# A change to a kernel

A Trainium2 kernel in Tile. Each change is traced through the code before it is run; then its result is given, and at the end why.

## The inputs

From the reference program:

~~~python
D_MODEL = 1024
BATCH = 1
SEQ = 512
DEPTH = 2
N_META = 16
CHUNK = 64
PAD = CHUNK - N_META
N_MIXERS = 2
RMS_EPS = 1e-6
RET_HEADS = 4
RET_DK = 256
RET_DV = 512
RET_QK = RET_HEADS * RET_DK
RET_V = RET_HEADS * RET_DV
RET_IN = 2 * RET_QK + 2 * RET_V
ROPE_BASE = 10000.0
DN_HEADS = 8
DN_DK = 128
DN_DV = 256
DN_QK = DN_HEADS * DN_DK
DN_V = DN_HEADS * DN_DV
DN_CONV_CH = 2 * DN_QK + DN_V
DN_IN = DN_CONV_CH + DN_V + 2 * DN_HEADS
CONV_K = 4
FFN_HIDDEN = ((8 * D_MODEL + 3 * 256 - 1) // (3 * 256)) * 256
N_RET_LAYERS = (DEPTH + 1) // 2
N_DN_LAYERS = DEPTH // 2
kernel_name = "hybrid_retention_gated_deltanet_meta"
_drawn_inputs = setup_inputs
def setup_inputs(seed: int = 0) -> dict:
    key = jax.random.key(seed)
    ks = jax.random.split(key, 20)
    f32 = jnp.float32
    nrm = lambda k, shape, fan_in: jax.random.normal(k, shape, f32) * (fan_in ** -0.5)
    gain = lambda k, shape: 1.0 + 0.02 * jax.random.normal(k, shape, f32)
    dt = jnp.exp(jax.random.uniform(ks[9], (N_DN_LAYERS, DN_HEADS), f32)
                 * (math.log(0.1) - math.log(0.001)) + math.log(0.001))
    return {
        "x": jax.random.normal(ks[0], (BATCH, SEQ, D_MODEL), f32),
        "meta_tokens": jax.random.normal(ks[1], (N_META, D_MODEL), f32),
        "mix_norm_w": gain(ks[2], (DEPTH, D_MODEL)),
        "ffn_norm_w": gain(ks[3], (DEPTH, D_MODEL)),
        "ret_w_in": nrm(ks[4], (N_RET_LAYERS, D_MODEL, RET_IN), D_MODEL),
        "ret_gn_w": gain(ks[5], (N_RET_LAYERS, RET_DV)),
        "ret_w_out": nrm(ks[6], (N_RET_LAYERS, RET_V, D_MODEL), RET_V),
        "dn_w_in": nrm(ks[7], (N_DN_LAYERS, D_MODEL, DN_IN), D_MODEL),
        "dn_conv_w": nrm(ks[8], (N_DN_LAYERS, CONV_K, DN_CONV_CH), CONV_K),
        "dn_a_log": jnp.log(jax.random.uniform(ks[10], (N_DN_LAYERS, DN_HEADS), f32, 1.0, 16.0)),
        "dn_dt_bias": dt + jnp.log(-jnp.expm1(-dt)),
        "dn_norm_w": gain(ks[11], (N_DN_LAYERS, DN_DV)),
        "dn_w_out": nrm(ks[12], (N_DN_LAYERS, DN_V, D_MODEL), DN_V),
        "ffn_w_gate": nrm(ks[13], (DEPTH, D_MODEL, FFN_HIDDEN), D_MODEL),
        "ffn_w_up": nrm(ks[14], (DEPTH, D_MODEL, FFN_HIDDEN), D_MODEL),
        "ffn_w_down": nrm(ks[15], (DEPTH, FFN_HIDDEN, D_MODEL), FFN_HIDDEN),
        "final_norm_w": gain(ks[16], (D_MODEL,)),
    }
def setup_inputs(seed=0):
    import zlib
    import numpy as np
    out = dict(_drawn_inputs(seed))
    spreads = {}
    factors = {'ffn_norm_w': 3.005, 'ret_gn_w': 3.975, 'dn_norm_w': 6.46, 'final_norm_w': 2.86}
    for name, (base, spread) in spreads.items():
        noise = np.random.default_rng([zlib.crc32(name.encode()), seed]).standard_normal(out[name].shape)
        drawn = base * np.exp(spread * noise) if base else spread * noise
        out[name] = __import__('jax').numpy.asarray(drawn.astype(out[name].dtype))
    for name, factor in factors.items():
        out[name] = (out[name] * factor).astype(out[name].dtype)
    return out
~~~

## The kernel

This version passes the check below. Parts that the changes do not touch are left out, as marked.

~~~python
import heapq
from contextlib import ExitStack
import concourse.bass as bass
import concourse.tile as tile
from concourse import mybir
from concourse._compat import with_exitstack
F32 = mybir.dt.float32
F32R = mybir.dt.float32r
AF = mybir.ActivationFunctionType
ALU = mybir.AluOpType
PSUM = bass.MemoryType.PSUM
P = 128
D = 1024
KT = D // P
NM = 16
NT = 512
T = NM + NT
HH = T // 2
EPS = 1e-6
RH = 4
DH = 8
# ... lines 22 to 34 left out
GATED = 10
RELOAD = 8
PLAIN = 4
OWN = 2
TO_ATTEND = 7
# ... lines 40 to 50 stand in the diff
    def __init__(self, ctx, tc, a):
        self.ctx, self.tc, self.nc, self.a = ctx, tc, tc.nc, a
        self.n = 0
        self.now, self.queued = 0, []
    def spawn(self, gen, delay=0):
        heapq.heappush(self.queued, (self.now + delay, self.nm(""), gen))
        return gen
    def run_next(self):
        due, _, gen = heapq.heappop(self.queued)
        self.now = max(self.now, due)
        for delay in gen:
            self.spawn(gen, delay)
            break
    def tick(self, n=1):
        until = self.now + n
        while self.queued and self.queued[0][0] <= until:
            self.run_next()
        self.now = until
    def flush(self, done=None):
        while self.queued and not (done and done()):
# ... lines 71 to 78 left out
    def pool(self, ctx, name, bufs, space=None):
        kw = {} if space is None else {"space": space}
        return ctx.enter_context(self.tc.tile_pool(name=name, bufs=bufs, **kw))
    def t(self, pool, shape, tag, dt=F32, bufs=None):
        kw = {} if bufs is None else {"bufs": bufs}
        return pool.tile(shape, dt, tag=tag, name=self.nm(tag), **kw)
    def psum_g(self):
        return self.t(self.psg, [P, 2, 512], "g")
    def psum_m(self):
        return self.t(self.psm, [P, 512], "m")
    def setup(self):
# ... lines 90 to 103 left out
        for half in range(2):
            c = slice(half * 512, half * 512 + 512)
            nc.sync.dma_start(self.h[:, half, :], a["hT"][half])
            nc.sync.dma_start(self.first_w[0][:, c], a["w_ret"][0, 0, 0, :, c])
        for _ in range(4):
            ps = self.psum_m()
# ... lines 110 to 115 left out
        self.ident = self.const("ident", [P, P], nc.gpsimd)
        self.mhalf = self.t(self.cp, [P, 1], "mhalf")
        nc.gpsimd.memset(self.mhalf, -0.5)
    def const(self, name, shape, eng):
        c = self.t(self.cp, shape, name)
        eng.dma_start(c, self.a[name])
        return c
    def late_consts(self):
# ... lines 124 to 127 left out
        self.later = self.const("later", [P, P], nc.gpsimd)
# ... lines 129 to 132 left out
    def load_w(self, src, n=1024, raw=None):
        nc = self.nc
        parts = [slice(0, n)]
# ... lines 136 to 138 left out
        else:
            parts = [slice(0, n // 2), slice(n // 2, n)]
        hi = self.t(self.wp, [P, 1024], "whi", F32R)
        lo = self.t(self.wp, [P, 1024], "wlo", F32R)
        for c in parts:
            nc.scalar.copy(hi[:, c], raw[:, c])
            nc.vector.tensor_tensor(lo[:, c], raw[:, c], hi[:, c].bitcast(F32), op=ALU.subtract)
        return hi, lo
    def raw_w(self):
        return self.t(self.wp, [P, 1024], "wraw", bufs=RAW)
# ... lines 149 to 155 left out
    def forms(self, st, fp, lo, hw, temp=None, pause=None):
# ... lines 157 to 162 left out
        for k0 in (0, 2):
# ... lines 164 to 169 left out
            def block(dst, n, k0=k0):
                kb, half = 4 * (int(n[0]) - 1) + k0, int(n[1]) - 1
                cs = slice(lo + half * hw, lo + half * hw + hw)
# ... lines 173 to 205 left out
    def hidden_forms(self, src, hw, tile_, pause):
# ... lines 207 to 211 left out
        for k0 in (0, 2):
            a, b = (
                self.t(self.tp, [P, T], "ra", bufs=4)[:, : 2 * hw].rearrange("p (a b) -> p a b", a=2) for _ in range(2)
# ... lines 215 to 241 left out
    def quad_fetch(self, q, n):
        q[n] = self.t(self.wp, [P, 1024], "wraw", bufs=RAW)
# ... lines 244 to 259 left out
    def quad(self, q, forms, hw, rows, following=None, onto=False, by_token=False):
# ... lines 261 to 265 left out
        xs, zs = x[:, :, :hw], z[:, :, :hw]
        nq = None if following is None else {"w": following, "parts": []}
        def add(dst, ps, op=ALU.add):
# ... lines 269 to 330 left out
    def strassen(self, raw, st, sp, hw, out):
# ... lines 332 to 334 left out
        xs, zs = x[:, :, :hw], z[:, :, :hw]
# ... lines 336 to 433 left out
        nc.scalar.activation(hi, hs, AF.Copy, scale=g)
# ... lines 435 to 467 left out
        nc.gpsimd.tensor_tensor(rc, rc, self.mhalf.to_broadcast([P, 5]), op=ALU.pow)
# ... lines 469 to 527 left out
    def ret_scores(self, rp, dp, hd, q, k, km, out):
        nc, a = self.nc, self.a
        dm = self.t(dp, [P, T], "dm")
        nc.sync.dma_start(dm[:96], a["decm"][:, hd, :])
        dr = self.t(dp, [P, T], "dr")[:, :NT]
# ... lines 533 to 551 left out
        def meta(c0, c1):
# ... lines 553 to 576 left out
        yield from self.together([(i, g) for i, g in enumerate((meta(NM, T), meta(0, NM), *map(tile_, range(4))))])
    def ret_values(self, rows, v3):
# ... lines 579 to 592 left out
        def meta():
# ... lines 594 to 601 left out
    def ret_attend(self, v3, sc, oraw, out):
# ... lines 603 to 607 left out
        def meta():
# ... lines 609 to 620 left out
        def tile_(v):
            vs = slice(v * P, (v + 1) * P)
# ... lines 623 to 636 left out
    def retention(self, st, ctx, nxt):
# ... lines 638 to 640 left out
        dr = self.pool(ctx, "retdram", 1, bass.MemoryType.DRAM)
# ... lines 642 to 644 left out
        d_sg = [self.t(dr, [P, 4, T], f"d_sg{hd}") for hd in range(3)]
# ... lines 646 to 666 left out
        rows = self.spawn(begin(), 8)
# ... lines 668 to 670 left out
        def plain(hd, kind, row, ws=None):
# ... lines 672 to 697 left out
        for hd in range(2):
            for row in range(2):
                for i, p in enumerate(plain(hd, G, row)):
                    sg = self.t(self.tp, [P, T], "ra", bufs=4)
# ... lines 702 to 728 left out
        def turn(rows, first=None):
# ... lines 730 to 747 left out
        def head(hd, rows, made=None, first=None):
# ... lines 749 to 760 left out
        def gated(hd, raw, sg, dst=None):
# ... lines 762 to 866 left out
        def norms():
# ... lines 868 to 879 left out
    def ffn_hidden(self, layer, st, lo, fp, up, name):
# ... lines 881 to 889 left out
        for jp in range(PLAIN // 2):
            raw = self.ffn_quad(a["w_gu"][layer, jp], up)
            w = {n: self.split_w(raw[n]) for n in (("11", "12") if jp == 0 else ("11", "12", "21", "22"))}
            for row in range(2):
# ... lines 894 to 906 left out
                if j == 0:
# ... lines 908 to 911 left out
                    plain = self.spawn(self.forms(st, up, lo, hw), 1)
# ... lines 913 to 916 left out
                tt = [self.t(self.tp, [P, T], "ra", bufs=4)[:, :nn] for _ in range(2)]
# ... lines 918 to 928 left out
        for jp in range(PLAIN // 2, FT // 2):
            raw = self.ffn_quad(a["w_gu"][layer, jp], up)
            def out(row, half, gate, u, jp=jp):
                j = 2 * jp + row - PLAIN
                cs = slice(half * hw, half * hw + hw)
# ... lines 934 to 936 left out
                nc.scalar.activation(s, gate, AF.Silu, scale=-1.0 if row else 1.0)
# ... lines 938 to 947 left out
    def hidden_parts(self, dp, hid, nn):
# ... lines 949 to 958 left out
        def form(name):
            return held.pop() if held else self.t(dp, [P, 4, hw], name, F32R)
        made = self.hidden_forms((late[:, 0:4], late[:, 4:8]), hw, form, DOWN_FORM)
        forms = next(made)
        return parts, forms, self.spawn(made, 1)
    def ffn0(self, st, ctx, nxt):
# ... lines 965 to 972 left out
        def plain(m):
            p = self.psum_g()
            for k0 in (0, nk // 2):
                w = self.load_w(a["w_d0"][m, :, k0 * P : (k0 + nk // 2) * P], nk // 2 * P)
                for i in range(nk // 2):
                    k = k0 + i
                    ws = slice(i * P, (i + 1) * P)
                    self.mm3(
                        [p[:, 0, :HH], p[:, 1, :HH]],
                        (w[0][:, ws], w[1][:, ws]),
                        [(parts[k][0][:, c], parts[k][1][:, c]) for c in (slice(0, HH), slice(HH, T))],
# ... lines 984 to 992 left out
        for i in range(2):
            rows = self.blocks(self.h[:, 4 * i : 4 * i + 4, :])
            q = self.quad(q, forms, HH, rows, None if i else a["w_dq"][1], onto=True)
        nst = nxt()
        def norms():
# ... lines 998 to 1000 left out
        early = self.spawn(norms(), 4)
# ... lines 1002 to 1012 left out
    def conv_evac(self, p, rb, mt):
# ... lines 1014 to 1017 left out
        acc = self.t(self.tp, [P, T], "ra", bufs=4)
        cw = self.convw
        nc.scalar.activation(acc, pad[:, :T], AF.Copy, scale=cw[:, mt, 0:1])
# ... lines 1021 to 1026 left out
    def dn_gates(self, sp, x, rb):
# ... lines 1028 to 1036 left out
        wst = self.t(sp, [P, KT, 48], "zl", F32R, bufs=3)
# ... lines 1038 to 1040 left out
        nc.vector.tensor_copy(pick, self.ident[:48, :16])
        nc.vector.tensor_copy(pick[32:48], self.ident[32:48, 32:48])
# ... lines 1043 to 1053 left out
        ba = self.t(self.tp, [P, T], "ra", bufs=4)[:48]
        nc.vector.tensor_tensor(self.halves(ba), p[:48, :, :HH], self.halves(rb[:48, :]), op=ALU.mult)
        bm = self.t(self.tp, [P, 96], "am", bufs=1)
# ... lines 1057 to 1059 left out
        pt = self.psum_m()
        for ch in range(5):
            src = bm[:48] if ch == 0 else ba[:, NM + (ch - 1) * P : NM + ch * P]
            n = src.shape[1]
            nc.tensor.matmul(pt[:n, ch * 16 : ch * 16 + 16], src, pick, start=True, stop=True)
        tmp = self.t(sp, [P, 4 * P], "zh", bufs=3)
        bt = tmp[:, :80].rearrange("p (a b) -> p a b", b=16)
        ax, xa, e, z, z2, q = (
            tmp[:, 80 + 40 * i : 120 + 40 * i].rearrange("p (a b) -> p a b", b=DH) for i in range(6)
        )
        nc.gpsimd.memset(bt[:, 0, :], 0.0)
        nc.scalar.copy(bt[:96, 0, :], pt[:96, :16])
        nc.scalar.copy(bt[:, 1:, :], pt[:, 16:80].rearrange("p (a b) -> p a b", b=16))
        S = [P, 5, DH]
        beta = self.t(gp, S, "beta")
        nc.scalar.activation(beta, bt[:, :, :DH], AF.Exp, scale=-1.0)
        nc.vector.tensor_scalar(beta, beta, 1.0, None, op0=ALU.add)
        nc.vector.reciprocal(beta, beta)
        nc.vector.tensor_tensor(xa, bt[:, :, DH:], dtb.unsqueeze(1).to_broadcast(S), op=ALU.add)
        nc.vector.scalar_tensor_tensor(ax, xa, -1.0, xa, op0=ALU.mult, op1=ALU.max)
        nc.scalar.activation(e, ax, AF.Exp, scale=-1.0)
# ... lines 1081 to 1089 left out
        nc.scalar.activation(alog, alog, AF.Exp)
        g = self.t(gp, S, "g_")
        nc.vector.scalar_tensor_tensor(
            g, q, -1.0, alog.unsqueeze(1).to_broadcast(S), op0=ALU.mult, op1=ALU.mult
# ... lines 1094 to 1098 left out
        n5 = 5 * DH
        yield GATE_STEPS[1]
        pg = self.psum_m()
        nc.tensor.matmul(pg[:, :n5], self.tri, gf, start=True, stop=True)
        nc.scalar.activation(self.egam.rearrange("p a b -> p (a b)"), pg[:, :n5], AF.Exp)
# ... lines 1104 to 1109 stand in the diff
        for dst, mat, meta in ((self.eglast, self.ones, self.ones[:NM, :]), (self.ekw, self.later, later3)):
            pg = self.psum_m()
            mm = nc.tensor.matmul
            df = dst.rearrange("p a b -> p (a b)")
            mm(pg[:, :DH], meta, gf[:NM, :DH], start=True, stop=True)
            mm(pg[:, DH:n5], mat, gf[:, DH:], start=True, stop=True)
            nc.scalar.activation(df, pg[:, :n5], AF.Exp)
        self.decm0 = self.t(gp, [NM, DH, NM], "decm0")
        S = [NM, DH, NM]
        glm = self.t(sp, S, "rr")
        nc.vector.tensor_tensor(
            glm,
            self.later[:NM, :NM].unsqueeze(1).to_broadcast(S),
            g[:NM, 0, :].unsqueeze(2).to_broadcast(S),
# ... lines 1124 to 1126 left out
        pm = self.psum_m()
        for hd in range(DH):
            nc.tensor.matmul(
                pm[:NM, hd * NM : (hd + 1) * NM], glm[:, hd, :], self.tri[:NM, :NM], start=True, stop=True
            )
        nc.scalar.activation(
            self.decm0, pm[:NM, : DH * NM].rearrange("p (a b) -> p a b", b=NM), AF.Exp
        )
# ... lines 1135 to 1166 stand in the diff
                w = self.load_w(a["w_dqk"][hd, 1 - s])
                p = self.psum_g()
                self.gemm(p, w, x, range(KT))
            else:
                p = first.pop(0)
# ... lines 1172 to 1183 stand in the diff
        for c in range(4):
            nc.tensor.transpose(pt[:, c * P : (c + 1) * P], t_[:, NM + c * P : NM + (c + 1) * P], self.ident)
        eq = self.eq[:, hd, :]
        for c in range(4):
            jk = self.t(self.sp, [P, P], "rh")
            nc.scalar.activation(jk, pt[:, c * P : (c + 1) * P], AF.Square, accum_out=eq[:, c : c + 1])
        yield 1
        nc.vector.tensor_scalar(eq, eq, EPS, EPS * P, op0=ALU.add, op1=ALU.mult)
    def dn_attention(self, pool, hd, zh, zl, norms, gt):
        nc = self.nc
        while self.decays <= hd:
            next(gt)
        for n in norms:
# ... lines 1197 to 1204 stand in the diff
            jk = self.t(self.sp, [P, P], "rh")
            nc.vector.scalar_tensor_tensor(
# ... lines 1207 to 1213 stand in the diff
        ps = []
        for cp in range(2):
            yield 1
            ps.append(self.psum_m())
            for ci in range(2):
                c = 2 * cp + ci
                self.mm3(
                    [ps[cp][:, ci * 256 : ci * 256 + 256]],
                    (zh[:, c, 0, :], zl[:, c, 0, :]),
                    [tuple(z[:, c].rearrange("p a b -> p (a b)") for z in (zh, zl))],
# ... lines 1224 to 1232 left out
        for c in range(4):
            nc.vector.scalar_tensor_tensor(
                mp[:, c],
                ps[c // 2][:, c % 2 * 256 : c % 2 * 256 + 256].rearrange("p (a b) -> p a b", a=2),
                cc[:, c + 1 : c + 2],
                dec[:, c, :].unsqueeze(1).to_broadcast([P, 2, P]),
# ... lines 1239 to 1251 stand in the diff
        nc.vector.tensor_scalar(d, d, -1.0, None, op0=ALU.mult)
        nc.vector.memset(d.rearrange("p j i -> p (j i)")[:, :: n + 1], 1.0)
        for j in range(1, n - 1):
            r = n - 1 - j
            S = [np_, j, r]
            t_ = tmp[:np_, : j * r].rearrange("p (a b) -> p a b", a=j)
            nc.vector.tensor_tensor(
                t_,
                d[:, 0:j, j : j + 1].to_broadcast(S),
                d[:, j : j + 1, j + 1 :].to_broadcast(S),
                op=ALU.mult,
            )
            nc.vector.tensor_tensor(d[:, 0:j, j + 1 :], d[:, 0:j, j + 1 :], t_, op=ALU.add)
# ... lines 1265 to 1317 stand in the diff
        for b in range(2):
            bs = slice(32 * b, 32 * b + 32)
            nc.scalar.copy(u64[bs, :, bs], ut[bs])
        yield
        ph = self.psum_m()
# ... lines 1323 to 1332 left out
        nc.scalar.copy(h1, ph[:, :128].rearrange("p (c i) -> p c i", c=4))
        yield
        pu = self.psum_m()
        for c in range(4):
            cs = slice(c * 32, c * 32 + 32)
            for a0 in (0, 64):
                bs = slice(a0 + 32, a0 + 64)
                mm(pu[a0 : a0 + 32, cs], h1[bs, c, :], uc[bs, c, :], start=True, stop=True)
            mm(pu[32:64, cs], uc[32:64, c, :], h1[32:64, c, :], start=True, stop=True)
# ... lines 1342 to 1346 left out
        ph = self.psum_m()
# ... lines 1348 to 1350 left out
        nc.scalar.copy(h2[64:128], ph[64:128, :256].rearrange("p (c i) -> p c i", c=4))
        yield
        pu = self.psum_m()
# ... lines 1354 to 1356 left out
    def dn_values(self, hd, x, rb, sp):
        a = self.a
        va = []
        for i in range(2):
            w = self.load_w(a["w_dv"][hd, i])
            va.append(self.conv_silu(w, x, rb, 16 + 2 * hd + i))
        self.spawn(self.dn_by_token(hd, va, sp), VALUES)
    def dn_by_token(self, hd, va, sp):
        nc = self.nc
        vs = self.t(sp, [P, 4, 256], "vs", bufs=4)
        v0 = self.t(sp, [96, 256], "v0", F32R, bufs=4)
# ... lines 1368 to 1371 left out
        pt = self.psum_m()
        for i in range(2):
            nc.tensor.transpose(pt[:96, i * P : (i + 1) * P], vm[:, i, :], self.ident)
        nc.scalar.activation(v0, pt[:96, :256], AF.Copy, scale=irk[:96, 0:1])
        nc.vector.scalar_tensor_tensor(
            v0[32:64], pt[32:64, :256], irk[32:64, 0:1], v0[32:64].bitcast(F32), op0=ALU.mult, op1=ALU.subtract
        )
        for cp in range(2):
            yield 1
            pt = self.psum_m()
            for ci in range(2):
                c0 = NM + (2 * cp + ci) * P
                for i in range(2):
                    o = ci * 256 + i * P
                    nc.tensor.transpose(pt[:, o : o + P], va[i][:, c0 : c0 + P], self.ident)
            for ci in range(2):
                c = 2 * cp + ci
                nc.scalar.activation(
                    vs[:, c, :], pt[:, ci * 256 : ci * 256 + 256], AF.Copy, scale=irk[:, c + 1 : c + 2]
                )
        self.vs[hd] = vs, v0
    def dn_silu_gate(self, hd, x, rb):
        nc, a = self.nc, self.a
        p = self.psum_g()
        for i in range(2):
            w = self.load_w(a["w_dg"][hd, i])
            self.gemm(p, w, x, range(KT), lo=NM, bank=i)
# ... lines 1399 to 1405 stand in the diff
        s = self.t(sp, [P, 256], "s")
        sh, sl = self.t(sp, [P, 256], "sh", F32R), self.t(sp, [P, 256], "sl", F32R)
        vs, v0 = vs
        on = vs
        u3 = self.u3[hd % 2]
        self.spread(u3, self.um[:, hd, :])
        self.spread(self.km, self.kmf[:, hd, :])
        ps = self.psum_m()
        mm(ps[:96, :256], u3, v0, start=True, stop=True)
        wm = self.t(sp, [P, 256], "rh", F32R)
        nc.scalar.copy(wm[:96], ps[:96, :256])
        nc.vector.tensor_tensor(wm[32:64], ps[32:64, :256], wm[32:64].bitcast(F32), op=ALU.subtract)
        nc.tensor.transpose(ps[:96, 256 : 256 + P], self.km, self.ident)
        kw = self.t(sp, [P, P], "kwf", F32R)
        kt_, kws = ps[:96, 256 : 256 + P], self.kws[:, hd, 0:1]
        nc.scalar.activation(kw[:96], kt_, AF.Copy, scale=kws[:96])
# ... lines 1422 to 1425 left out
        ps = self.psum_m()
        mm(ps[:, :256], kw[:96], wm[:96], start=True, stop=True)
        nc.scalar.copy(s, ps[:, :256])
        self.split(sh, sl, s)
        yield
        for c in range(4):
            col = slice(c + 1, c + 2)
            zh = self.t(sp, [P, 4, P], "zh", F32R, bufs=3)
            zl = self.t(sp, [P, 4, P], "zl", F32R, bufs=3)
            self.split(zh, zl, z[:, c])
            ps = self.psum_m()
            self.mm3([ps[:, :256]], (zh[:, 0, :], zl[:, 0, :]), [(sh, sl)], True, True, late=True)
            rr = self.t(sp, [P, 256], "rr")
            nc.vector.scalar_tensor_tensor(
                rr, ps[:, :256], self.ngam[:, c + 1, hd : hd + 1], vs[:, c, :], op0=ALU.mult, op1=ALU.add
# ... lines 1441 to 1443 left out
            self.mm3([ps[:, 256:]], (zh[:, 1, :], zl[:, 1, :]), [(sh, sl)], True, True)
            oq = self.t(sp, [P, 256], "oq")
            nc.scalar.activation(oq, ps[:, 256:], AF.Copy, scale=self.egam[:, c + 1, hd : hd + 1])
            yield
            ps = self.psum_m()
            self.mm3([ps[:, :256]], (zh[:, 2, :], zl[:, 2, :]), [(rh, rl)], True, True, late=True)
            wh, wl = self.t(sp, [P, 256], "wh", F32R), self.t(sp, [P, 256], "wl", F32R)
            self.split(wh, wl, ps[:, :256])
            if c < 3:
                kt_ = ps[:, 256 : 256 + P]
                nc.tensor.transpose(kt_, z[:, c, 0, :], self.ident)
                kh, kl = self.t(sp, [P, P], "kh", F32R), self.t(sp, [P, P], "kl", F32R)
                kws = self.kws[:, hd, col]
                nc.scalar.activation(kh, kt_, AF.Copy, scale=kws)
                nc.vector.scalar_tensor_tensor(
                    kl, kt_, kws, kh.bitcast(F32), op0=ALU.mult, op1=ALU.subtract
                )
            yield
            ps = self.psum_m()
            if c < 3:
                self.mm3([ps[:, :256]], (kh, kl), [(wh, wl)], True, True, late=True)
# ... lines 1465 to 1468 left out
            self.mm3([ps[:, 256:]], (zh[:, 3, :], zl[:, 3, :]), [(wh, wl)], True, True)
# ... lines 1470 to 1477 left out
            nc.scalar.activation(on[:, c, :], oq, AF.Copy, scale=ss)
            yield
        self.on[hd] = on
    def dn_gated(self, hd, oh, ol):
        nc = self.nc
        on = self.on.pop(hd)
        sg = self.t(self.gp, [P, 2, NT], "sg", bufs=2)
        nc.sync.dma_start(sg, self.d_sg[:, hd])
        for v in range(2):
            po = self.psum_m()
            for c in range(4):
                nc.tensor.transpose(po[:, c * P : (c + 1) * P], on[:, c, v * P : (v + 1) * P], self.ident)
            t_ = sg[:, v, :]
# ... lines 1491 to 1493 left out
    def dn_head(self, hd, z, sp, og):
        yield from self.dn_merge(hd, z, sp)
        yield
        yield from self.dn_scan(hd, z, self.vs.pop(hd), sp)
        yield
        self.dn_gated(hd, *og())
    def dn_states(self, sp, op):
# ... lines 1501 to 1511 stand in the diff
            def gated(pair=pair, og=og):
                if not og:
                    og += [self.t(op, [P, 4, NT], "oh", F32R), self.t(op, [P, 4, NT], "ol", F32R)]
                return og
            heads = [self.dn_head(hd, z, sp, gated) for hd, z in zip(hds, zs)]
            while heads:
                for g in list(heads):
                    try:
                        next(g)
# ... lines 1521 to 1523 left out
            self.og[pair] = og
    def dn_out(self, pair, done=None):
        a = self.a
        self.flush(lambda: pair in self.og)
        oh, ol = self.og[pair]
        for mp in range(4):
            w = self.load_w(a["w_do"][pair, mp])
            p = self.psum_g()
            for mi in range(2):
                for k in range(4):
                    ws = slice(mi * 512 + k * P, mi * 512 + (k + 1) * P)
# ... lines 1535 to 1538 left out
            hs = self.h[:, 2 * mp : 2 * mp + 2, NM:]
            if done is None:
                self.nc.vector.tensor_tensor(hs, hs, p, op=ALU.add)
            else:
                for mi in range(2):
                    self.nc.vector.tensor_tensor(hs[:, mi, :], hs[:, mi, :], p[:, mi, :], op=ALU.add)
                    done(2 * mp + mi)
    def deltanet(self, st, ctx, nxt):
        nc, a = self.nc, self.a
        x = (st["hi"], st["lo"])
        self.gp = gp = self.pool(ctx, "dn", 1)
# ... lines 1550 to 1559 stand in the diff
        for nme in ("ssk", "cc", "kws", "irk"):
            setattr(self, nme, self.t(gp, [P, DH, 5], nme))
        nc.gpsimd.memset(self.ssk, 1.0)
        self.eq = self.t(gp, [P, DH, 4], "eq")
        self.kmf = self.t(gp, [P, DH, NM], "kmf")
        self.um = self.t(gp, [96, DH, NM], "um", F32R)
        self.km = self.t(gp, [P, 96], "km")
        self.vm = self.t(gp, [P, 2, 96], "vm")
        self.u3 = [self.t(gp, [96, 96], f"u3{i}", F32R) for i in range(2)]
        self.pads = [self.t(gp, [P, T + 4], f"pad{i}") for i in range(2)]
        for pad in self.pads:
# ... lines 1571 to 1578 stand in the diff
                self.dn_silu_gate(next(gates), x, rb)
        def values(pair):
            for hd in (2 * pair, 2 * pair + 1):
                self.dn_values(hd, x, rb, sp)
        rows = self.spawn(self.row_rsqrt(self.xp, st["acc"], D, st), ROWS)
        ws = [self.load_w(a["w_dqk"][0, i]) for i in range(2)]
        first = [self.psum_g() for i in range(2)]
        self.gemm_pair(first, ws, x)
        self.finish(rows)
        rb = st["rb"]
        gt = self.spawn(self.dn_gates(sp, x, rb))
        for hd in range(DH):
# ... lines 1591 to 1601 stand in the diff
        self.spawn(self.dn_states(sp, op))
        for pair in range(4):
            gate(GATES[pair])
            if pair > 0:
                self.dn_out(pair - 1)
            if pair < 3:
                values(pair + 1)
# ... lines 1609 to 1611 left out
    def ffn1(self, st, ctx, out):
# ... lines 1613 to 1624 left out
        def residual():
            y = self.t(self.xp, [P, 4, D], "xhi")
            for b in range(4):
                for kh in range(2):
                    pt = self.psum_m()
                    for k in range(4):
                        nc.tensor.transpose(
                            pt[:, k * P : (k + 1) * P],
                            self.h[:, 4 * kh + k, NM + b * P : NM + (b + 1) * P],
                            self.ident,
                        )
                    nc.scalar.copy(y[:, b, kh * 512 : kh * 512 + 512], pt)
            return y
        for half in range(2):
# ... lines 1639 to 1641 left out
            else:
                pp = [self.psum_m() for _ in range(4)]
            hs = slice(half * 512, half * 512 + 512)
            held = []
            apart = LAST if half else 1
            for kp in range(pairs):
                held.append((kp, self.load_w(a["w_d1"][half, kp])))
# ... lines 1649 to 1652 left out
                if kp >= pairs - apart:
                    if len(held) < apart:
# ... lines 1655 to 1657 left out
                for k, i, b, w in steps:
                    kt, bs = 2 * k + i, slice(b * P, (b + 1) * P)
                    self.mm3(
                        [pp[b]],
                        (parts[kt][0][:, bs], parts[kt][1][:, bs]),
# ... lines 1663 to 1669 left out
            if half == 0:
                q = self.quad_start(a["w_dr"][0])
                for i in range(2):
                    fs = [slice(i * 512 + r * 256, i * 512 + r * 256 + 256) for r in range(2)]
                    rows = [[y[:, 2 * c : 2 * c + 2, f] for c in range(2)] for f in fs]
                    q = self.quad(q, forms, NT // 2, rows, None if i else a["w_dr"][1], onto=True, by_token=True)
            for b in range(4):
                jk = self.t(self.tp, [P, T], "ra", bufs=4)[:, :512]
# ... lines 1678 to 1684 left out
                r = self.t(dp, [P, 1], "fr", bufs=2)
# ... lines 1686 to 1689 left out
                nc.scalar.activation(y[:, b, :512], y[:, b, :512], AF.Copy, scale=r)
                rows = out[0, b * P : (b + 1) * P, :]
                nc.sync.dma_start(rows[:, :512], y[:, b, :512])
                nc.vector.scalar_tensor_tensor(y[:, b, hs], y[:, b, hs], r, fnw[:, hs], op0=ALU.mult, op1=ALU.mult)
                nc.scalar.dma_start(rows[:, 512:], y[:, b, hs])
# ... lines 1695 to 1719 left out
def _layout(v):
# ... lines 1721 to 1737 left out
    rows = np.stack(
# ... lines 1739 to 1745 left out
    rows = np.stack([rows[:, :, r, :, :, kh] for r, kh in ((0, 0), (1, 0), (1, 1), (0, 1))], axis=2)
    o["w_ret"] = c(rows.transpose(0, 1, 2, 4, 3, 5).reshape(RH, 3, 4, P, 1024))
# ... lines 1748 to 1763 left out
    dr = d1[n : n + KT].reshape(2, 4, P, 2, 2, 256)
    dr = np.stack([dr[k, :, :, :, r] for r, k in ((0, 0), (1, 0), (1, 1), (0, 1))], axis=0)
    o["w_dr"] = c(dr.transpose(3, 0, 2, 1, 4).reshape(2, 4, P, 1024))
# ... lines 1767 to 1783 left out
def _constants():
    import numpy as np
    o = {}
    o["ident"] = np.eye(P, dtype=np.float32)
    o["tri"] = np.triu(np.ones((P, P), np.float32))
    o["later"] = np.tril(np.ones((P, P), np.float32), -1)
    half = P
    inv = np.float32(10000.0) ** (-np.arange(half, dtype=np.float32) / np.float32(half))
    ang = np.arange(T, dtype=np.float32)[None, :] * inv[:, None].astype(np.float32)
# ... lines 1793 to 1800 left out
    dm = np.zeros((96, RH, T), np.float32)
# ... lines 1802 to 1823 left out
~~~

## The check

Each version is built for the chip and then run in the instruction-level simulator with its race detector on. The run must end, and the outputs must be finite and agree with the reference within bounds. A version can fail by a data race, a semaphore race, a deadlock, NaN or inf, wrong values, a read of memory that it has not written, or a refusal by the build. The simulator fills memory that was never written with NaN and refuses most reads of bytes that still belong to an earlier tile. Tile gives a tile its slot at its first write; tiles of one tag take their slots in the order in which the code first writes them, while other ready work may be reordered; a deadlock over slots is found when the kernel is built.

## Change 1, to the kernel above

~~~diff
--- before.py
+++ after.py
@@ -40,11 +40,14 @@
 ROWS = 5
 POW = 5
 NORMS = 10
-ATTEND = 10
+ATTEND = 13
+ATTEND_LAST = 8
+ROWS_IN = (2, 10)
+PAIRS_APART = 14
+MASKED = 4
 VALUES = 6
 GATE_STEPS = (3, 6, 3)
 GATES = [2, 1, 1, 2]
-DECAYS = (1, 1, 14, 1, 1, 14, 1, 1)
 HOP = 1.6
 LAST = 2
 class Hybrid:
@@ -1104,6 +1107,19 @@
         nc.vector.tensor_scalar(self.ngam, self.egam, -1.0, None, op0=ALU.mult)
         sums = self.t(sp, [P, P], "kl")
         nc.vector.tensor_scalar(sums[:, :n5], pg[:, :n5], -1.0, None, op0=ALU.mult)
+        apart = self.t(sp, [P, P], "kh")
+        nc.vector.tensor_scalar(apart, self.later, 1e30, None, op0=ALU.mult)
+        pt = self.psum_m()
+        nc.tensor.transpose(pt[:n5, :P], sums[:, :n5], self.ident)
+        rows = self.t(sp, [P, P], "kl")
+        nc.scalar.copy(rows[:n5], pt[:n5, :P])
+        nc.sync.dma_start(self.d_g, rows[:n5])
+        by_head = self.d_g.rearrange("(a b) i -> b a i", b=DH)
+        def rows_in(pair):
+            for hd in (2 * pair, 2 * pair + 1):
+                self.dec[hd] = self.t(sp, [P, 4, P], ("zh", "zl")[pair % 2], bufs=3)
+                nc.sync.dma_start(self.dec[hd], by_head[hd, 1:].unsqueeze(0).to_broadcast([P, 4, P]))
+        rows_in(0)
         later3 = self.t(sp, [NM, P], "oq")
         nc.gpsimd.memset(later3, 0.0)
         self.spread(later3[:, :96], self.later[:NM, :NM])
@@ -1135,32 +1151,27 @@
         nc.vector.tensor_tensor(
             self.decm0, self.decm0, self.tri[:NM, :NM].unsqueeze(1).to_broadcast([NM, DH, NM]), op=ALU.mult
         )
-        apart = self.t(sp, [P, P], "kh")
-        nc.vector.tensor_scalar(apart, self.later, 1e30, None, op0=ALU.mult)
-        pt = self.psum_m()
-        nc.tensor.transpose(pt[:n5, :P], sums[:, :n5], self.ident)
-        rows = self.t(sp, [P, P], "kl")
-        nc.scalar.copy(rows[:n5], pt[:n5, :P])
-        nc.sync.dma_start(self.d_g, rows[:n5])
-        by_head = self.d_g.rearrange("(a b) i -> b a i", b=DH)
-        for hd in range(DH):
-            yield DECAYS[hd]
-            de = self.t(sp, [P, 2, 4, P], "vs", bufs=4)
-            nc.sync.dma_start(de[:, 0], by_head[hd, 1:].unsqueeze(0).to_broadcast([P, 4, P]))
-            nc.gpsimd.tensor_tensor(
-                de[:, 0], de[:, 0], apart.unsqueeze(1).to_broadcast([P, 4, P]), op=ALU.add
-            )
-            for c in range(4):
-                o = (c + 1) * DH + hd
-                nc.scalar.activation(
-                    de[:, 1, c], de[:, 0, c], AF.Exp, scale=-1.0, bias=sums[:, o : o + 1]
+        for pair in range(DH // 2):
+            hds = (2 * pair, 2 * pair + 1)
+            if pair == 1:
+                yield PAIRS_APART
+            if pair > 0:
+                while self.attended < 2 * (pair - 1):
+                    yield 1
+                rows_in(pair)
+            yield ROWS_IN[pair > 0]
+            for hd in hds:
+                nc.gpsimd.tensor_tensor(
+                    self.dec[hd], self.dec[hd], apart.unsqueeze(1).to_broadcast([P, 4, P]), op=ALU.add
                 )
-            nc.sync.dma_start(self.d_dec[:, hd], de[:, 1])
-            self.decays = hd + 1
+            yield MASKED
+            for hd in hds:
+                for c in range(4):
+                    o, de = (c + 1) * DH + hd, self.dec[hd][:, c]
+                    nc.scalar.activation(de, de, AF.Exp, scale=-1.0, bias=sums[:, o : o + 1])
+            self.decays = 2 * pair + 2
     def dn_keys(self, pool, hd, x, rb, first, gt):
         nc, a = self.nc, self.a
-        zz = self.t(pool, [P, 2, 4, 2, P], "z", F32R)
-        zh, zl = zz[:, 0], zz[:, 1]
         norms = []
         for s, base in ((1, 0), (0, 8)):
             if first is None:
@@ -1172,12 +1183,17 @@
             t_ = self.conv_evac(p, rb, base + hd)
             real = t_[:, NM:].rearrange("p (c i) -> p c i", c=4)
             nc.sync.dma_start(self.d_kq[:, hd, :, s, :], real)
+            if s == 1:
+                zz = self.t(pool, [P, 2, 4, 2, P], "z", F32R)
+                zh, zl = zz[:, 0], zz[:, 1]
             self.split(zh[:, :, s, :], zl[:, :, s, :], real)
             if s == 0:
                 nc.vector.tensor_copy(self.kmf[:, hd, :], t_[:, :NM])
             else:
                 norms.append(self.spawn(self.dn_norms(hd, t_), NORMS))
-        return self.spawn(self.dn_attention(pool, hd, zh, zl, norms, gt), ATTEND)
+        return self.spawn(
+            self.dn_attention(pool, hd, zh, zl, norms, gt), ATTEND if hd < DH - 1 else ATTEND_LAST
+        )
     def dn_norms(self, hd, t_):
         nc = self.nc
         pt = self.psum_m()
@@ -1197,8 +1213,7 @@
             self.finish(n)
         ssk = self.ssk[:, hd, :]
         cc, kws, irk = self.cc[:, hd, :], self.kws[:, hd, :], self.irk[:, hd, :]
-        dec = self.t(pool, [P, 4, P], "zh", bufs=3)
-        nc.sync.dma_start(dec, self.d_dec[:, hd])
+        dec = self.dec.pop(hd)
         mp = self.t(pool, [P, 4, 2, P], "vs", bufs=4)
         def diagonal(dst, ps):
             n = ps.shape[1]
@@ -1207,7 +1222,7 @@
                 jk[:n, :n], ps, 1.0, self.ident[:n, :n], op0=ALU.mult, op1=ALU.mult, accum_out=dst
             )
         self.spread(self.km, self.kmf[:, hd, :])
-        yield 2
+        yield 5
         pk = self.psum_m()
         nc.tensor.matmul(pk[:96, :96], self.km, self.km, start=True, stop=True)
         diagonal(ssk[:96, 0:1], pk[:96, :96])
@@ -1239,13 +1254,13 @@
                 op0=ALU.mult,
                 op1=ALU.mult,
             )
-        eng = nc.sync if hd < DH - 1 else nc.gpsimd
-        eng.dma_start(self.d_mp[:, 4 * hd : 4 * hd + 4], mp)
+        nc.sync.dma_start(self.d_mp[:, 4 * hd : 4 * hd + 4], mp)
         nc.vector.scalar_tensor_tensor(
             self.decm0[:, hd, :], pk[:NM, :NM], cc[:NM, 0:1], self.decm0[:, hd, :], op0=ALU.mult, op1=ALU.mult
         )
         nc.vector.tensor_tensor(kws, cc, self.ekw[:, :, hd], op=ALU.mult)
         nc.gpsimd.tensor_tensor(irk, irk, self.half.to_broadcast([P, 5]), op=ALU.pow)
+        self.attended = hd + 1
     def substitute(self, d, tmp, n):
         nc = self.nc
         np_ = d.shape[0]
@@ -1265,53 +1280,36 @@
             yield 1
     def dn_inverse(self, sp):
         nc = self.nc
-        d = self.t(sp, [P, 32, 32], "vs", bufs=4)
-        queues = (nc.gpsimd, nc.sync)
-        def blocks_in(q0, q1):
-            for b in range(4):
-                bs = slice(32 * b, 32 * b + 32)
-                nc.gpsimd.dma_start(
-                    d[32 * b + q0 : 32 * b + q1], self.d_mp[bs, q0:q1, 0, bs].rearrange("j q i -> q j i")
-                )
-        def blocks_out(q0, q1):
-            for b in range(4):
-                bs, qs = slice(32 * b, 32 * b + 32), slice(32 * b + q0, 32 * b + q1)
-                queues[b % 2].dma_start(self.d_mp[bs, q0:q1, 0, bs].rearrange("j q i -> q j i"), d[qs])
-        blocks_in(0, 4 * DH - 4)
-        yield
-        blocks_in(4 * DH - 4, 4 * DH)
-        tmp, meta = (self.t(sp, [P, 4, P], "zh", bufs=3).rearrange("p a b -> p (a b)")[:, :256] for i in range(2))
-        dm = meta[:DH].rearrange("p (j i) -> p j i", j=NM)
-        nc.gpsimd.dma_start(self.d_m0, self.decm0)
-        nc.gpsimd.dma_start(dm, self.d_m0.rearrange("j h i -> h j i"))
-        for hd in range(2):
-            self.dn_load(hd, sp)
+        zz = self.t(sp, [P, 4, 4, P], "z").rearrange("p a b c -> p (a b c)")
+        d = zz[:, :1024].rearrange("p (j i) -> p j i", j=32)
+        tmp = zz[:, 1024:1280]
+        dm = zz[:DH, 1280:1536].rearrange("p (j i) -> p j i", j=NM)
+        for b in range(4):
+            bs = slice(32 * b, 32 * b + 32)
+            eng = (nc.sync, nc.scalar)[b % 2]
+            eng.dma_start(d[bs], self.d_mp[bs, :, 0, bs].rearrange("j q i -> q j i"))
+        yield from self.substitute(d, tmp, 32)
+        for b in range(4):
+            bs = slice(32 * b, 32 * b + 32)
+            eng = (nc.sync, nc.scalar)[b % 2]
+            eng.dma_start(self.d_x[bs].rearrange("j q i -> q j i"), d[bs])
+            eng.dma_start(self.d_mp[bs, :, 0, bs].rearrange("j q i -> q j i"), d[bs])
+        nc.sync.dma_start(self.d_m0, self.decm0)
+        nc.sync.dma_start(dm, self.d_m0.rearrange("j h i -> h j i"))
+        yield from self.substitute(dm, tmp, NM)
+        nc.sync.dma_start(self.d_m1.rearrange("j h i -> h j i"), dm)
         um = self.t(sp, [96, DH, NM], "rr")
         nc.gpsimd.memset(um, 0.0)
-        yield from self.substitute(d, tmp, 32)
-        blocks_out(0, 8)
-        for hd in range(2):
-            self.dn_load_solved(hd, queues[hd])
-        blocks_out(8, 4 * DH)
-        yield from self.substitute(dm, tmp, NM)
-        nc.gpsimd.dma_start(self.d_m1.rearrange("j h i -> h j i"), dm)
         for b in range(3):
-            queues[b % 2].dma_start(um[32 * b : 32 * b + NM], self.d_m1)
+            (nc.sync, nc.scalar)[b % 2].dma_start(um[32 * b : 32 * b + NM], self.d_m1)
         nc.scalar.copy(self.um, um)
         nc.vector.tensor_tensor(self.um[64:96], um[64:96], self.um[64:96].bitcast(F32), op=ALU.subtract)
-    def dn_load(self, hd, sp):
-        z = self.zs[hd] = self.t(sp, [P, 4, 4, P], "z")
-        self.nc.sync.dma_start(z[:, :, 0:2, :], self.d_kq[:, hd])
-    def dn_load_solved(self, hd, eng):
-        eng.dma_start(self.zs[hd][:, :, 2:4, :], self.d_mp[:, 4 * hd : 4 * hd + 4])
     def dn_merge(self, hd, z, sp):
         nc = self.nc
         mm = nc.tensor.matmul
         uc = self.t(sp, [P, 4, 32], "wh")
         ut = self.t(sp, [P, 4, 32], "wl")
-        for b in range(4):
-            bs = slice(32 * b, 32 * b + 32)
-            nc.scalar.copy(uc[bs], z[bs, :, 2, bs])
+        nc.sync.dma_start(uc, self.d_x[:, 4 * hd : 4 * hd + 4])
         nc.vector.transpose(ut.rearrange("p a b -> p (a b)"), uc.rearrange("p a b -> p (a b)"))
         u64 = self.t(sp, [64, 4, 64], "oq")
         nc.gpsimd.memset(u64[0:32, :, 32:64], 0.0)
@@ -1399,7 +1397,7 @@
         sg = self.t(self.gp, [P, 2, NT], "sg", bufs=2)
         nc.vector.tensor_tensor(sg, p, rb[:, NM:].unsqueeze(1).to_broadcast([P, 2, NT]), op=ALU.mult)
         nc.scalar.activation(sg, sg, AF.Silu)
-        nc.scalar.dma_start(self.d_sg[:, hd], sg)
+        nc.sync.dma_start(self.d_sg[:, hd], sg)
     def dn_scan(self, hd, z, vs, sp):
         nc = self.nc
         mm = nc.tensor.matmul
@@ -1501,11 +1499,12 @@
         nc = self.nc
         for pair in range(4):
             hds = (2 * pair, 2 * pair + 1)
-            if pair > 0:
-                for hd in hds:
-                    self.dn_load(hd, sp)
-                    self.dn_load_solved(hd, nc.sync)
-            zs = [self.zs.pop(hd) for hd in hds]
+            zs = []
+            for hd in hds:
+                z = self.t(sp, [P, 4, 4, P], "z")
+                nc.sync.dma_start(z[:, :, 0:2, :], self.d_kq[:, hd])
+                nc.sync.dma_start(z[:, :, 2:4, :], self.d_mp[:, 4 * hd : 4 * hd + 4])
+                zs.append(z)
             while not all(hd in self.vs for hd in hds):
                 yield 1
             og = []
@@ -1550,10 +1549,10 @@
         self.sp = sp = self.pool(ctx, "scan", 2)
         op = self.pool(ctx, "og", 1)
         dr = self.pool(ctx, "dram", 1, bass.MemoryType.DRAM)
-        self.d_dec = self.t(dr, [P, DH, 4, P], "d_dec")
         self.d_kq = self.t(dr, [P, DH, 4, 2, P], "d_kq")
         self.d_mp = self.t(dr, [P, 4 * DH, 2, P], "d_mp")
         self.d_g = self.t(dr, [5 * DH, P], "d_g")
+        self.d_x = self.t(dr, [P, 4 * DH, 32], "d_x")
         self.d_m0 = self.t(dr, [NM, DH, NM], "d_m0")
         self.d_sg = self.t(dr, [P, DH, 2, NT], "d_sg")
         self.d_m1 = self.t(dr, [NM, DH, NM], "d_m1")
@@ -1571,8 +1570,8 @@
             nc.gpsimd.memset(pad[:, :3], 0.0)
         for z in (self.km, self.vm, *(u.bitcast(F32) for u in self.u3)):
             nc.gpsimd.memset(z, 0.0)
-        self.vs, self.on, self.og, self.zs = {}, {}, {}, {}
-        self.decays = 0
+        self.vs, self.on, self.og = {}, {}, {}
+        self.decays, self.dec, self.attended = 0, {}, 0
         gates = iter(range(DH))
         def gate(n):
             for _ in range(n):
@@ -1591,11 +1590,9 @@
             att = self.dn_keys(sp, hd, x, rb, first if hd == 0 else None, gt)
             if hd in KEY_GATES:
                 gate(KEY_GATES[hd])
-        inv = self.dn_inverse(sp)
-        next(inv)
         self.dn_values(0, x, rb, sp)
         self.finish(att)
-        self.spawn(inv)
+        inv = self.spawn(self.dn_inverse(sp))
         self.dn_values(1, x, rb, sp)
         gate(FIRST_GATES)
         self.finish(inv)
~~~

### Trace

1. Hunks in diff order.
- Constants: `ATTEND` 10→13; `ATTEND_LAST`, `ROWS_IN`, `PAIRS_APART`, `MASKED` added; `DECAYS` removed.
- `dn_gates`: `apart` (tag "kh"), transpose of `sums`, `rows` ("kl"), `d_g` and `rows_in(0)` move before `later3`. Decay tiles become `self.dec[hd]` in "zh"/"zl", `bufs=3`. `d_dec` is gone.
- `dn_keys`: "z" tile named later; last attention delay is 8.
- `dn_attention`: `dec` popped from SBUF; `yield 2`→`yield 5`; `d_mp` stored from sync; `self.attended` set.
- `dn_inverse`: `d`, `tmp`, `dm` become slices of one "z" tile; all eight heads go in and out at once; new DRAM `d_x`; `dn_load*` removed.
- `dn_merge`: `uc` loaded from `d_x`.
- `dn_silu_gate`: DMA queue only. `dn_states`: loads every pair itself. `deltanet`: `d_x`, new state, `inv` spawned after `finish(att)`.

2. Moved block in `dn_gates`. `sums[:, :n5]` is written by the vector op just above, `self.later` by a constant DMA, and `pt[:n5, :P]` by the transpose, before `nc.scalar.copy(rows[:n5], pt[:n5, :P])`. `d_g` is [40,128] and rows[:40] fills it. The "kl" tag has two slots (pool `bufs` 2): `sums`, then `rows`. The next printed "kl" is in `dn_scan`, spawned after `finish(inv)`, past the last read of `sums`. `apart` holds one "kh" slot and nothing printed takes "kh" before the scan. Closed.

3. Decay values. Row i carries -G_i; `apart` adds 1e30 where partition p is greater than i; the activation gives exp(-(-G_i + mask) - G_p), so exp(G_i - G_p) for p ≤ i and 0 elsewhere. The in-place form `nc.scalar.activation(de, de, ...)` reads and writes the same elements one for one. The GpSimd add has only SBUF operands. The arithmetic equals the removed loop.

4. Slots of "zh" and "zl" (three each). "zh" in order: `tmp`, dec0, dec1, then dec4, dec5. "zl": `wst`, dec2, dec3, then dec6, dec7. Can dec4 or dec5 wait on a reader that comes later in code? `tmp` is used up in the gate arithmetic; dec5 needs dec0 or dec1 freed. The guard `while self.attended < 2 * (pair - 1)` for pair 2 demands attended ≥ 2, so heads 0 and 1 have already issued their reads. Pair 3 demands 4, so heads 2 and 3. Pair 1 demands 0, and its slots are the two beside `wst`. No first write waits on a later-coded reader here. Hidden lines 1028 to 1053 might hold a further "zl" tile, but that would be gate input, used before the decays. Closed.

5. Can `while self.decays <= hd: next(gt)` spin for ever? It advances only `gt`, so if `gt` sits in the attended loop, nothing else moves. Head 4 needs pair 2, which needs head 1 finished; head 6 needs pair 3, which needs head 3 finished. Each is three heads back. The tick inside `gemm` is left out; at one tick per k, a head costs 16 ticks. With t0 for head 0: attention 1 starts near t0+29 and, after yields 5, 1, 1, ends near t0+36; attention 4 starts near t0+77. Attention 3 ends near t0+68; attention 6 starts near t0+109. The order holds unless a head costs under about 3 ticks, while two eight-tile gemms stand in each. For heads 0 to 3 the guard is at 0 and every `next(gt)` makes progress. Pair 1: attention 0's `next(gt)` drops the +14, so t0+14 or so, +10, +4, near t0+28, before attention 2 at t0+45. No spin on that spacing.

6. Shared `self.km`. `self.spread(self.km, ...)` now stands five ticks before `matmul(pk[:96, :96], self.km, self.km)`. If another attention spread in that window, values would be wrong. Attention 6 spreads near t6+13 and multiplies at t6+18; attention 7 with `ATTEND_LAST` 8 spreads at t6+16+8 = t6+24. Ordinary heads are 16 apart. The scan's own spread of `km` comes after `finish(inv)`. The margin is six ticks under the assumed tick.

7. Does `finish(att)` cover head 6? Attention 6 ends near t6+20, before attention 7 begins at t6+24. Hence all `d_mp` stores precede `dn_inverse` in code. `mp` is filled in both halves before its DMA (the other half in left-out lines), the same tile as before.

8. `dn_keys`: `if s == 1:` is the first loop trip, `((1, 0), (0, 8))`, so `zz` exists for s = 0. The slot is taken at the first write in either form. "z" order: heads 0 to 7, inverse, then state pairs. The inverse tile takes head 6's slot when its readers end; the state tiles follow. For pair 0 one z waits for the inverse tile's last reader, the `d_m1` store, already issued by `finish(inv)`.

9. `dn_inverse` views. The flat tile is 2048 wide: d 0:1024, tmp 1024:1280, dm 1280:1536. The worst `tmp` use for n = 32 is j·(31-j) = 15·16 = 240 ≤ 256; for n = 16, 7·8 = 56. The d load covers partitions 32b+q with q 0..31 and all j, i, so the `tensor_scalar` over d reads nothing unwritten. `dm` gets 8 partitions of 16·16 from `d_m0`. The rearranges of `zz`, `d` and `dm` join or split contiguous dims. The two SBUF inputs of each vector op start at partition 0, so the different-quadrant hang named in the Trainium skill's "VectorE: DVE Perf Modes" page does not arise.

10. DRAM order. Loads from `d_mp`, solve, then stores to `d_x` and `d_mp` on sync or scalar. The Trainium skill's "DMA: Bandwidth & Descriptors" says one queue does not order two DMAs; only the completion semaphore does. `d_mp`, `d_x`, `d_m0`, `d_m1` are pool tiles, so their accesses are tracked and waits made: `d_m0` store then load, `d_m1` store then three loads, `d_mp` store then `z[:, :, 2:4, :]`. The four blocks of each store are disjoint. The SBUF sides take partitions in dim 0 only, the permuted side being DRAM. `um` is fully memset before partial loads.

11. `dn_merge`. Formerly uc[32b+j, c, i] = z[32b+j, c, 2, 32b+i], the solved `d_mp`. Now d_x[32b+j, 4hd+c, i] = d[32b+4hd+c, j, i], the same number. Shape [128,4,32] matches `uc`, and all 128 rows of `d_x` are written. `uc` is F32 as before, so no rounding demand is introduced. The [128,4,32] fits the "wh" slot.

12. Removed names. `self.zs`, `DECAYS` and `d_dec` have no printed reader left. `vs` loses the `de` tiles and the inverse's `d`, so four slots carry only `mp` and values. `queues` is gone with its uses. No tag grows, since every tile is no larger than one already on its tag. PSUM: the gate's `pt` is a short-lived `psum_m` tile, merely earlier; no new one is held over a yield.

13. Weighing. No certain fault was found. The riskiest new access is the reuse of "zh"/"zl" slots by dec4 to dec7, closed by `while self.attended < 2 * (pair - 1)`; next come the `km` window and the possible spin, both resting on the unseen tick of `gemm`, where the constants agree with 16 ticks a head. The forecast is a pass.

Verdict before the run: it passes the check (chance of passing: 80 in 100).

### Result

The version passed the check. It also gave the right result on a Trainium2 chip.

## Why change 1 passed

A near version produced NaN or inf:

~~~text
NonfiniteError: d_mp_01404_9135 has 4096 nan elements, 14.285714285714285%
~~~

From that version to this one (the hunks that bear on the fault; 8 others are left out):

~~~diff
--- before.py
+++ after.py
@@ -41,7 +41,8 @@
 POW = 5
 NORMS = 10
-ATTEND = 17
-ATTEND_LAST = 10
+ATTEND = 13
+ATTEND_LAST = 8
 ROWS_IN = (2, 10)
+PAIRS_APART = 14
 MASKED = 4
 VALUES = 6
@@ -1279,43 +1281,28 @@
     def dn_inverse(self, sp):
         nc = self.nc
-        d = self.t(sp, [P, 32, 32], "vs", bufs=4)
-        queues = (nc.gpsimd, nc.sync)
-        def blocks_in(q0, q1):
-            for b in range(4):
-                bs = slice(32 * b, 32 * b + 32)
-                nc.gpsimd.dma_start(
-                    d[32 * b + q0 : 32 * b + q1], self.d_mp[bs, q0:q1, 0, bs].rearrange("j q i -> q j i")
-                )
-        def blocks_out(q0, q1):
-            for b in range(4):
-                bs, qs = slice(32 * b, 32 * b + 32), slice(32 * b + q0, 32 * b + q1)
-                queues[b % 2].dma_start(self.d_mp[bs, q0:q1, 0, bs].rearrange("j q i -> q j i"), d[qs])
-        blocks_in(0, 4 * DH - 4)
-        yield
-        blocks_in(4 * DH - 4, 4 * DH)
-        tmp, meta = (self.t(sp, [P, 4, P], "zh", bufs=3).rearrange("p a b -> p (a b)")[:, :256] for i in range(2))
-        dm = meta[:DH].rearrange("p (j i) -> p j i", j=NM)
-        nc.gpsimd.dma_start(self.d_m0, self.decm0)
-        nc.gpsimd.dma_start(dm, self.d_m0.rearrange("j h i -> h j i"))
-        for hd in range(2):
-            self.dn_load(hd, sp)
+        zz = self.t(sp, [P, 4, 4, P], "z").rearrange("p a b c -> p (a b c)")
+        d = zz[:, :1024].rearrange("p (j i) -> p j i", j=32)
+        tmp = zz[:, 1024:1280]
+        dm = zz[:DH, 1280:1536].rearrange("p (j i) -> p j i", j=NM)
+        for b in range(4):
+            bs = slice(32 * b, 32 * b + 32)
+            eng = (nc.sync, nc.scalar)[b % 2]
+            eng.dma_start(d[bs], self.d_mp[bs, :, 0, bs].rearrange("j q i -> q j i"))
+        yield from self.substitute(d, tmp, 32)
+        for b in range(4):
+            bs = slice(32 * b, 32 * b + 32)
+            eng = (nc.sync, nc.scalar)[b % 2]
+            eng.dma_start(self.d_x[bs].rearrange("j q i -> q j i"), d[bs])
+            eng.dma_start(self.d_mp[bs, :, 0, bs].rearrange("j q i -> q j i"), d[bs])
+        nc.sync.dma_start(self.d_m0, self.decm0)
+        nc.sync.dma_start(dm, self.d_m0.rearrange("j h i -> h j i"))
+        yield from self.substitute(dm, tmp, NM)
+        nc.sync.dma_start(self.d_m1.rearrange("j h i -> h j i"), dm)
         um = self.t(sp, [96, DH, NM], "rr")
         nc.gpsimd.memset(um, 0.0)
-        yield from self.substitute(d, tmp, 32)
-        blocks_out(0, 8)
-        for hd in range(2):
-            self.dn_load_solved(hd, queues[hd])
-        blocks_out(8, 4 * DH)
-        yield from self.substitute(dm, tmp, NM)
-        nc.gpsimd.dma_start(self.d_m1.rearrange("j h i -> h j i"), dm)
         for b in range(3):
-            queues[b % 2].dma_start(um[32 * b : 32 * b + NM], self.d_m1)
+            (nc.sync, nc.scalar)[b % 2].dma_start(um[32 * b : 32 * b + NM], self.d_m1)
         nc.scalar.copy(self.um, um)
         nc.vector.tensor_tensor(self.um[64:96], um[64:96], self.um[64:96].bitcast(F32), op=ALU.subtract)
-    def dn_load(self, hd, sp):
-        z = self.zs[hd] = self.t(sp, [P, 4, 4, P], "z")
-        self.nc.sync.dma_start(z[:, :, 0:2, :], self.d_kq[:, hd])
-    def dn_load_solved(self, hd, eng):
-        eng.dma_start(self.zs[hd][:, :, 2:4, :], self.d_mp[:, 4 * hd : 4 * hd + 4])
     def dn_merge(self, hd, z, sp):
         nc = self.nc
@@ -1604,9 +1591,7 @@
             if hd in KEY_GATES:
                 gate(KEY_GATES[hd])
-        inv = self.dn_inverse(sp)
-        next(inv)
         self.dn_values(0, x, rb, sp)
         self.finish(att)
-        self.spawn(inv)
+        inv = self.spawn(self.dn_inverse(sp))
         self.dn_values(1, x, rb, sp)
         gate(FIRST_GATES)
~~~

The easiest place to break is the order between the `d_mp` stores in `dn_attention` and the inverse's loads. Tile builds dependencies from the order in which the code issues accesses. A load issued before its store therefore reads whatever the DRAM holds. Here `self.finish(att)` stands before `inv = self.spawn(self.dn_inverse(sp))`, so every load follows head 7's store. Head 6's attention falls due before head 7's as long as head 7's keys take more than five ticks (13 less 8).

The near version called `next(inv)` straight after the key loop. That issued `blocks_in(0, 4 * DH - 4)`, which reads 28 columns, or seven heads, before `self.finish(att)`. One load covers 32·28·32 = 28672 elements. The message's 4096 = 32·4·32 is one head of the seven, exactly 14.2857%. That head is likely head 6: with `ATTEND = 17` its attention had not stored when `next(inv)` ran. The message names only the buffer, but the size fits no other printed load.

The starting kernel had the same early `next(inv)`. Its `ATTEND = 10` likely let head 6 finish during head 7's keys; the tick count is not printed. The new version does not need head 6 done by the end of head 7's keys, only before head 7's attention is done. The order of issue comes from the code, and the NaN fill from the check's statement.

The trace in hindsight. The forecast was right. Step 7 decided it: `finish(att)`, with head 6 ending before head 7, puts all stores before the inverse's loads. Step 13 ranked the "zh"/"zl" slots as riskiest instead.
Step 5, "two eight-tile gemms stand in each", is false for head 0, which takes `first.pop(0)`; heads 1 to 7 run two.
Step 9, "each vector op start at partition 0", is false for the `um[64:96]` subtraction: both inputs start at 64, the same quadrant, so its finding stands.
Step 7, "the other half in left-out lines", is false: the printed loop over `c` writes `mp[:, c]`, which is both halves, so `mp` is full before its DMA all the same.
Steps 5, 6 and 7 rest on a guessed 16 ticks a head, and step 4 partly on left-out gate lines. The pass settles, for this version, the spin, the `km` window and the slot doubts; the chip run gave the right result too.

To carry over. When delayed generators store to a DRAM buffer and another loads it, check that the code issues the load after every one of those stores, not only after the last generator's. When a NaN message gives a count and a share, divide them to find the size of the load, and so which load fits; the share tells how much of it was NaN.
